# A change to a kernel

A Trainium2 kernel in raw Bass. Each change is traced through the code before it is run; then its result is given, and at the end why.

## The inputs

From the reference program:

~~~python
D_MODEL = 1024
BATCH = 1
SEQ = 512
DEPTH = 2
CHUNK = 64
D_MIX = D_MODEL
A_WIDTH = D_MIX // 4
A_HEADS = 4
A_HEAD_DIM = A_WIDTH // A_HEADS
A_BLOCK = 128
POOL_WINDOWS = (2, 4, 8, 16)
B_WIDTH = D_MIX // 4
B_GROUP_DIM = B_WIDTH // len(POOL_WINDOWS)
C_WIDTH = D_MIX - A_WIDTH - B_WIDTH
C_HEADS = 8
C_HEAD_DIM = C_WIDTH // C_HEADS
ROPE_BASE = 10000.0
IN_COLS = 2 * A_WIDTH + B_WIDTH + 4 * C_WIDTH
D_FF = ((8 * D_MODEL // 3 + 127) // 128) * 128
CONV_WIDTH = 3
EPS = 1e-6
DEPTH_2 = 1
D_RNN = D_MODEL // 2
RNN_BLOCKS = 8
RNN_BLOCK = D_RNN // RNN_BLOCKS
CONV_WIDTH_2 = 4
LRU_C = 8.0
N_HEADS = 8
HEAD_DIM = 64
N_KV = 2
REP = N_HEADS // N_KV
D_ATT = N_HEADS * HEAD_DIM
CMP_LEN = 32
CMP_STRIDE = 16
CMP_HIDDEN = 256
SLC_BLOCK = 64
SLC_TOPK = 16
WINDOW = 512
Q_BLOCK = 64
D_FF_2 = 4 * D_MODEL
NEG = -1e30
FORCED = 1e4
_drawn_inputs = setup_inputs
def setup_inputs(seed=0):
    out = dict(first_inputs(seed))
    for name, value in second_inputs(seed + 1).items():
        if name != "x":
            out[name + "_2"] = value
    return out
def setup_inputs(seed=0):
    import zlib
    import numpy as np
    out = dict(_drawn_inputs(seed))
    spreads = {}
    factors = {'a_vnorm_g': 5.748, 'lru_ba_2': 56.751, 'lru_bx_2': 25.725, 'cmp_pos_k_2': 8.0}
    for name, (base, spread) in spreads.items():
        noise = np.random.default_rng([zlib.crc32(name.encode()), seed]).standard_normal(out[name].shape)
        drawn = base * np.exp(spread * noise) if base else spread * noise
        out[name] = __import__('jax').numpy.asarray(drawn.astype(out[name].dtype))
    for name, factor in factors.items():
        out[name] = (out[name] * factor).astype(out[name].dtype)
    return out
~~~

## The kernel

This version passes the check below. Parts that the changes do not touch are left out, as marked.

~~~python
import numpy as np
import concourse.bass as bass
from concourse import mybir
from contextlib import ExitStack
F32 = mybir.dt.float32
F32R = mybir.dt.float32r
ALU = mybir.AluOpType
ACT = mybir.ActivationFunctionType
AX = mybir.AxisListType
P = 128
S = 512
D = 1024
KT = D // P
# ... lines 14 to 25 left out
RING = 3
# ... lines 27 to 34 left out
FF0 = WO2 + 4
SLABS = FF0 + 2 * NG2
OWN = WO2
# ... lines 38 to 46 left out
PC_RCONV = PC_POSTMLP + 8
# ... lines 48 to 75 left out
def constants():
# ... lines 77 to 96 left out
    for first in range(2):
        for g, w in enumerate(POOL_WINDOWS):
            lag = tb[None, :] - p[:, None]
            cnt = np.minimum(tb + 1, w) if first == 0 else np.full(BANDW, w)
            band[:, first, g] = np.where((lag >= 0) & (lag < w), 1.0 / cnt[None, :], 0.0) - (lag == 0)
# ... lines 102 to 112 left out
def build(nc, weights, ada, params, xin, wsT, bsb_in, bw_in, cst1, cst2, gatew, w2k, w2v_in, lruw, frow_in, yout):
    ctx = ExitStack()
    with ctx:
        top = [16512]
        def at(name, shape, dt, offset):
            return nc.alloc_sbuf_tensor_at(name, shape, dt, offset=offset)
# ... lines 119 to 124 left out
        def sem(name):
            return ctx.enter_context(nc.semaphore(name))
        x = keep("x", [P, KT, S])
        xh = keep("xh", [P, KT, S], F32R)
        xl = keep("xl", [P, KT, S], F32R)
# ... lines 130 to 135 left out
        mod = keep("mod", [P, 48])
# ... lines 137 to 141 left out
        gains = keep("gains", [P, 4, KT])
# ... lines 143 to 187 left out
        t2 = keep("t2", [P, C2_N])
        def c2(name):
            a, w = C2[name]
            return t2[:, a:a + w]
        dup, alibi, slopes, seen = c2("dup"), c2("alibi"), c2("slopes"), c2("seen")
        alibi_c = c2("alibi_c").rearrange("p (i c) -> p i c", c=32)
        gw = keep("gw", [P, KT, 24])
        gwh = keep("gwh", [P, KT, 24], F32R)
        gwl = keep("gwl", [P, KT, 24], F32R)
        w2kp = keep("w2kp", [P, 2, 2, P])
        w2v = keep("w2v", [P, 2, HD])
        lru = keep("lru", [P, 2, 4, P])
        hid = keep("hid", [P, 2, 2, 2, 32])
        hbias = keep("hbias", [P, 4])
        kcT = keep("kcT", [P, 32])
        vcs = keep("vcs", [32, P])
        hraw = keep("hraw", [P, 2, GRP])
        gate_t = keep("gate_t", [24, S])
        gates = keep("gates", [P, NT, 24])
        soft = keep("soft", [P, 4, 18])
        cst = keep("cst", [P, 4, 2 * NT])
        kcv_at = top[0]
        kcv = keep("kcv", [P, 2, S])
        vv = keep("vv", [P, NT, GRP])
        sqb2 = at("sqb2", [P, 2, S], F32, kcv_at)
        nt2 = at("nt2", [P, 2, S], F32, kcv_at + 4096)
        ksw = keep("ksw", [P, 2, S])
        q2 = keep("q2", [P, 4, S])
        gg = keep("gg", [P, 4, S])
        cx = keep("cx", [P, 4, S])
        big = max(top[0], kcv_at + 40960)
        rr = at("rr", [P, 4, S], F32, big)
        ii = at("ii", [P, 4, S], F32, big + 8192)
        mm = at("mm", [P, 4, S], F32, big + 16384)
        kkh = at("kkh", [P, 2, KKW], F32R, big + 24576)
        kkl = at("kkl", [P, 2, KKW], F32R, big + 24576 + size([P, 2, KKW]))
        assert big + 24576 + 2 * size([P, 2, KKW]) <= 229368, big
        att = at("att", [P, 4, S], F32, big)
        pb = at("pb", [P, 3, 2, S], F32, big + 8192)
        tsl = at("tsl", [P, 2, 2, S], F32, big + 20480)
        pt = at("pt", [P, 2, 2, NT, P], F32, big + 28672)
        ptc = at("ptc", [32, 2, S], F32, big + 36864)
        frow = at("frow", [P, D], F32, big + 16384)
        g1row = at("g1row", [P, D], F32, kcv_at + 36864)
        g3row = at("g3row", [P, D], F32, big + 40960)
        adab_tail = at("adab_tail", [P, ADA_SLABS - LAYERS * NG, KT, GRP], F32, big)
        assert big + 45056 <= 229368, big
        ymix = at("ymix", [P, KT, S], F32, big)
        yg = at("yg", [P, KT, S], F32, big + 16384)
        x2sq = at("x2sq", [P, 2, 2, S], F32, kcv_at + 8192)
        ff_at = kcv_at + 8192
        ah2 = at("ah2", [P, 3, 2, S], F32R, ff_at)
# ... lines 240 to 244 left out
        ps = ctx.enter_context(nc.psum_tensor("ps", [P, 8, S], F32))
        def bank(b):
            return ps[:, b, :]
        raw_loaded = [sem(f"raw_loaded{s}") for s in range(RING)]
        hi_made = sem("hi_made")
        slab_split = sem("slab_split")
        late_split = sem("late_split")
# ... lines 252 to 267 left out
        nt_ready, nh_ready, nl_ready = sem("nt_ready"), sem("nh_ready"), sem("nl_ready")
# ... lines 269 to 286 left out
        down_done, ffn_added = sem("down_done"), sem("ffn_added")
        ada_loaded, ada_done, ada_evac = sem("ada_loaded"), sem("ada_done"), sem("ada_evac")
        ada_term, ada_summed = sem("ada_term"), sem("ada_summed")
        xf_ready = sem("xf_ready")
        gains_ready = sem("gains_ready")
        zeroed = sem("zeroed")
        gwh_ready, gw_split = sem("gwh_ready"), sem("gw_split")
        proj2_evac = sem("proj2_evac")
        dup_ready, kkh_ready, kk_split = sem("dup_ready"), sem("kkh_ready"), sem("kk_split")
        gates_sig, gates_ready = sem("gates_sig"), sem("gates_ready")
        hbias_ready, hid_ready = sem("hbias_ready"), sem("hid_ready")
        kcv_ready, kcv_evac = sem("kcv_ready"), sem("kcv_evac")
        hraw_ready, hraw_turned = sem("hraw_ready"), sem("hraw_turned")
        gate_sum, gates_turned, gates_kept = sem("gate_sum"), sem("gates_turned"), sem("gates_kept")
        rnn_low = sem("rnn_low")
        cx_init, cx_mid, cx_done = sem("cx_init"), sem("cx_mid"), sem("cx_done")
        lru_ready, sig_ready, th_ready, sqrt_ready = sem("lru_ready"), sem("sig_ready"), sem("th_ready"), sem("sqrt_ready")
        ix_ready = sem("ix_ready")
        decay_ready, aa_ready, uu_ready, scan_ready, rnn_ready = (sem("decay_ready"), sem("aa_ready"), sem("uu_ready"),
                                                              sem("scan_ready"), sem("rnn_ready"))
        staged2, s2_done, sc_done, exp_done, rs_ready, p_ready = (sem("staged2"), sem("s2_done"), sem("sc_done"),
                                                                 sem("exp_done"), sem("rs_ready"), sem("p_ready"))
        cmp_step = sem("cmp_step")
# ... lines 310 to 316 stand in the diff
        x2sq_ready, x2sd_ready, r2_ready, r2_diag = sem("x2sq_ready"), sem("x2sd_ready"), sem("r2_ready"), sem("r2_diag")
        rl_ready, ab_ready, ah2_ready, act2_split = sem("rl_ready"), sem("ab_ready"), sem("ah2_ready"), sem("act2_split")
        down2_done, y2_added = sem("down2_done"), sem("y2_added")
        stored = sem("stored")
        block = ctx.enter_context(nc.Block())
        tensor_counts = (ada_done,)
        scalar_counts = (rl_ready, ah2_ready)
        vector_counts = (ada_evac, ada_summed, up_scaled, conv_done, ffn_added, a_ready, act_split, y2_added, act2_split, ab_ready)
        def past(eng, s, n):
            eng.wait_ge(s, n + 1)
        def col(i, n=1):
            return prm[:, i:i + n] if isinstance(i, int) else prm[:, bass.ds(i, n)]
        def cols(t, i, n):
            return t[:, i:i + n] if isinstance(i, int) else t[:, bass.ds(i, n)]
        ws_f = ws[:, :, :].rearrange("p a b -> p (a b)")
        mix_bank = (0, 4, 2, 6)
        s_units = ((0,), (1, 3), (2,))
        s_banks = ((0, 1), (4, 5), (6, 7), (4, 5))
        s_cols = (0, 0, 0, 384)
        soffs = (0, 512, 1024, 896)
        mean_bank = (3, 3, 3, 2)
        halves = (slice(0, HD), slice(HD, P))
        UNITS = 4 * 9
# ... lines 340 to 346 left out
        def _(sp):
# ... lines 348 to 350 left out
            def cols_dram(n):
                return weights[n, :, :] if isinstance(n, int) else weights[bass.ds(n, 1), :, :].rearrange("a p c -> p (a c)")
# ... lines 353 to 356 left out
                sp.dma_start(x[:, 2 * i:2 * i + 2, :], xin[:, 2 * i:2 * i + 2, :]).then_inc(x_loaded[i], 16)
            sp.dma_start(raw[:, 0, half:SLABW], weights[0, :, half:SLABW]).then_inc(raw_loaded[0], 16)
            sp.dma_start(x[:, 4:KT, :], xin[:, 4:KT, :]).then_inc(x_loaded[2], 16)
            load(1, 1)
            load(2, 2)
            sp.dma_start(ws[:, :, :], wsT).then_inc(ws_loaded, 16)
            with sp.Fori(1, SLABS // RING) as i:
                for s in range(RING):
                    load(i * RING + s, s)
            for n in range(SLABS // RING * RING, SLABS):
                load(n, n % RING)
            for o in range(KT):
                b = half_of(o)
                sp.wait_ge(x2_ready, KT + o + 1)
                sp.dma_start(yout[:, b, :], x[:, b, :]).then_inc(stored, 16)
            sp.wait_ge(stored, 16 * KT)
        @block.gpsimd
        def _(pool):
            def low(n, s):
                pool.wait_ge(hi_made, n + 1)
                pool.tensor_tensor(wl[:, s, :], raw[:, s, :], wh[:, s, :].bitcast(F32), ALU.subtract).then_inc(late_split, 1)
            for n in range(OWN, OWN + 3):
                low(n, n % RING)
# ... lines 380 to 390 stand in the diff
                    low(i * RING + s, s)
            for n in range(SLABS // RING * RING, SLABS):
                low(n, n % RING)
        @block.tensor
        def _(pe):
            pe.sem_inc(slab_used, RING)
            for s in tensor_counts:
                pe.sem_inc(s, 1)
            def product(out, w_hi, w_lo, m_hi, m_lo, start, stop):
                pe.matmul(out, w_hi, m_hi, start=start, stop=False)
                pe.matmul(out, w_hi, m_lo, start=False, stop=False)
                return pe.matmul(out, w_lo, m_hi, start=False, stop=stop)
# ... lines 403 to 409 stand in the diff
                    pe.wait_ge(*(ready or split(n)))
                order = [(m, i) for m in ms for i in range(len(kts))]
                if fresh is not None or free is not None:
                    order.sort(key=lambda o: o[1])
                for m, i in order:
                    if first and m == 0 and i == 0:
                        pe.wait_ge(first_split, 1)
                    if first and m == 0 and i == KT // 2:
                        pe.wait_ge(*split(n))
                    if fresh is not None and m == 0:
                        pe.wait_ge(fresh[0], fresh[1] + i + 1)
                    kt = kts[i]
                    w = slice(kt * GRP + m * P, kt * GRP + m * P + P)
                    last = product(bank(b0 + m), wh[:, s, w], wl[:, s, w], xh[:, kt, :], xl[:, kt, :],
                                   start and i == 0, stop and i == len(kts) - 1)
                    if half is not None and m == 0 and i == len(kts) - 1:
                        last.then_inc(half, 1)
                    elif free is not None and m == 1 and i < len(kts) - 1:
                        last.then_inc(free, 1)
                if stop and ms[-1] == 1:
                    last.then_inc(slab_used, 1)
            def slab_tm(n, s, b0):
                pe.wait_ge(*split(n))
                for i in range(NT):
                    out = ps[:, b0 + i // 2, (i % 2) * GRP:(i % 2 + 1) * GRP]
                    tok = slice(i * P, (i + 1) * P)
                    for kt in range(KT):
                        w = slice(kt * GRP, (kt + 1) * GRP)
                        last = product(out, xh[:, kt, tok], xl[:, kt, tok], wh[:, s, w], wl[:, s, w], kt == 0, kt == KT - 1)
# ... lines 439 to 464 left out
            for l in range(LAYERS):
# ... lines 466 to 471 left out
                for c in range(W_IN):
                    if c >= 3:
                        evacuated(c - 3)
                    if c in fm_slabs:
                        slab_fm(n0 + c, c % RING, 2 * (c % 3), fresh=(nl_ready, l * 2 * KT) if c == 0 else None,
                                first=c == 0 and l == 0)
# ... lines 478 to 585 left out
                def up(j, n, s, fresh=None):
                    past(pe, up_scaled, l * 4 * NG + j * 4 - 2 if fresh is None else l * 4 * NG)
                    slab_fm(n, s, 0, fresh, ready=(slab_split, n + 1))
# ... lines 589 to 591 left out
                    slab_fm(n + 1, (s + 1) % RING, 2, ready=(slab_split, n + 2))
                def down(j, par, n, s):
                    past(pe, act_split, l * 2 * NG + j * 2 + 2)
                    pe.wait_ge(slab_split, n + 1)
# ... lines 596 to 604 left out
                up(0, n0 + MLP0, MLP0 % RING, fresh=(nl_ready, l * 2 * KT + KT))
# ... lines 606 to 615 left out
            def turn_x(half, t, b):
                for i in range(4):
                    last = pe.transpose(ps[:, b, i * P:(i + 1) * P], x[:, 4 * half + i, tokens(t)], ident)
                last.then_inc(xt_done, 1)
# ... lines 620 to 631 left out
            def project(c, ms=(0, 1)):
# ... lines 633 to 639 left out
                else:
                    slab_fm(n, n % RING, 2 * (c % 2), fresh=(nl_ready, 4 * KT) if c == 0 else None, ms=ms)
# ... lines 642 to 704 left out
            for kt in range(KT):
                last = product(ps[0:24, 4, :], gwh[:, kt, :], gwl[:, kt, :], xh[:, kt, :], xl[:, kt, :], kt == 0, kt == KT - 1)
# ... lines 707 to 784 left out
            def out_tokens(n, f, i, kts, start, stop):
                s = n % RING
                for c, kt in enumerate(kts):
                    w = slice((kt % 4) * S, (kt % 4 + 1) * S)
                    last = product(bank(NT * f + i), xh[:, kt, tokens(i)], xl[:, kt, tokens(i)], wh[:, s, w], wl[:, s, w],
# ... lines 790 to 825 left out
                pe.wait_ge(r2_diag, t + 1)
                turned_over((0, 1, 2, 3, 4, 5), (t,))
            turned_over((6, 7), (0, 1))
            pe.wait_ge(r2_diag, 3)
            turned_over(range(KT), (2,))
            pe.wait_ge(r2_diag, 4)
            for kt in range(KT):
                turn_x2(kt, 3).then_inc(xt_done, 1)
            def up2(g, n, s, fresh=None):
                past(pe, rl_ready, g * 2)
                slab_fm(n, s, 0, fresh)
            def down2_part(o, par, s, start, stop):
                i, f = divmod(o, 2)
                for kt in range(2):
                    w = slice(kt * D + f * S, kt * D + f * S + S)
                    last = product(bank(2 + o % 4), ah2[:, par, kt, tokens(i)], al2[:, par, kt, tokens(i)], wh[:, s, w], wl[:, s, w],
                                   start and kt == 0, stop and kt == 1)
                return last
            def down2(g, par, n, s):
                past(pe, act2_split, g * 2 + 2)
                pe.wait_ge(*split(n))
                past(pe, y2_added, g * 8)
                for o in range(KT):
                    if o >= 4:
# ... lines 850 to 855 stand in the diff
                    up2(it * 3 + (1 + v), n, (FF0 + 1 + 2 * v) % RING)
                    down2(it * 3 + v, v, n + 1, (FF0 + 2 + 2 * v) % RING)
            for g in range(NG2 - 3, NG2):
                n = FF0 - 1 + 2 * g
                up2(g, n, n % RING)
                if g < NG2 - 1:
                    down2(g - 1, (g - 1) % 3, n + 1, (n + 1) % RING)
            last_two = ((NG2 - 2, SLABS - 2), (NG2 - 1, SLABS - 1))
            def last_part(o, which):
                g, n = last_two[which]
                return down2_part(o, g % 3, n % RING, which == 0, which == 1)
            past(pe, act2_split, 2 * NG2 - 2)
            pe.wait_ge(*split(SLABS - 2))
            past(pe, y2_added, KT * (NG2 - 2))
            for o in range(4):
                last_part(o, 0)
            past(pe, act2_split, 2 * NG2)
            pe.wait_ge(*split(SLABS - 1))
            for o in range(4):
                last_part(o, 1).then_inc(down2_done, 1)
            for o in range(4, KT):
                past(pe, y2_added, KT * (NG2 - 2) + o - 3)
                last_part(o, 0)
                last_part(o, 1).then_inc(down2_done, 1)
        @block.scalar
        def _(act):
# ... lines 882 to 885 left out
            def high(n, s, third):
                act.wait_ge(raw_loaded[s], third * 16 + 16)
                act.activation(wh[:, s, :], raw[:, s, :], ACT.Copy).then_inc(hi_made, 1)
# ... lines 889 to 892 left out
            def square(nk, i, buf, src, th, gain=1.0):
                if i >= 2:
                    act.wait_ge(sq_added, th * (KT - 2) + max(1, i - 2))
                act.activation(buf[:, i % 2, :], src[:, i, :], ACT.Square, scale=gain).then_inc(sq_ready, 1)
            def root(th):
                act.wait_ge(sum_done, th + 1)
                act.activation(std[:, :], bank(7), ACT.Sqrt, bias=eps[:, :], scale=1.0 / D).then_inc(std_ready, 1)
            def root_tokens(th):
                act.wait_ge(sum_done, th + 1)
                act.activation(inv_tok[:, 0, :], ps[:, 7, 0:NT], ACT.Sqrt, bias=eps[:, :], scale=1.0 / D).then_inc(std_ready, 1)
            def flatten(n):
                act.dma_start(rows[n, :].rearrange("(k p) -> p k", p=P), gains[:, n, :], allow_slow_non_contiguous=True).then_inc(row_moved, 16)
# ... lines 905 to 907 left out
            def highs(sk, buf, shift):
                for i in range(KT):
                    act.wait_ge(nt_ready, (sk - 2 * LAYERS) * KT + i + 1)
                    act.activation(xh[:, i, :], buf[:, i % 2, :], ACT.Identity, bias=mod[:, shift + i:shift + i + 1])\
                       .then_inc(nh_ready, 1)
            def high_x(i, gain):
                act.activation(xh[:, i, :], x[:, i, :], ACT.Copy, scale=gain).then_inc(nh_ready, 1)
            half = SLABW // 2
            act.wait_ge(first_loaded, 16)
            act.activation(wh[:, 0, 0:half], raw[:, 0, 0:half], ACT.Copy).then_inc(first_hi, 1)
            act.wait_ge(params_loaded, 16)
            for i in range(KT):
                if i in (0, 2, 4):
                    act.wait_ge(x_loaded[i // 2], 16)
                if i == 4:
                    act.wait_ge(raw_loaded[0], 16)
                    act.activation(wh[:, 0, half:SLABW], raw[:, 0, half:SLABW], ACT.Copy).then_inc(hi_made, 1)
# ... lines 925 to 930 left out
            for l in range(LAYERS):
# ... lines 932 to 947 left out
                act.activation(rtok[:, :], ps[:, 7, 0:NT], ACT.Copy).then_inc(rt_ready, 1)
                act.wait_ge(rt_ready, l + 1)
                def evacuate_tokens(c):
                    used(n0 + c)
                    for i in range(NT):
                        src = ps[:, 2 * (c % 3) + i // 2, (i % 2) * GRP:(i % 2 + 1) * GRP]
                        dst = va[:, i, :] if c == 1 else xb[:, i, :] if c == 2 else vr[:, i, (c - 7) * GRP:(c - 6) * GRP]
                        last = act.activation(dst, src, ACT.Gelu_apprx_tanh if c == 1 else ACT.Copy, scale=rtok[:, i:i + 1])
# ... lines 956 to 962 left out
                act.activation(vss[:, 1, :], vss[:, 0, :], ACT.Sqrt, bias=eps[:, :], scale=1.0 / GRP).then_inc(vstd_ready, 1)
                for c in range(2, W_IN):
# ... lines 965 to 974 left out
                    if c == 3 and l == 0:
                        act.activation(silu_c[:, :], col(PC_C, KT), ACT.Silu).then_inc(silu_c_ready, 1)
                        act.wait_ge(lru_step, 1)
                        act.activation(lru_c[:, 1, :], lru_c[:, 0, :], ACT.Exp, scale=-1.0).then_inc(lru_exp, 1)
# ... lines 979 to 985 left out
                    if c == 8:
                        for pair in range(2):
                            act.wait_ge(pool_ready, l * 2 + pair + 1)
                            act.activation(pooled[:, pair, :], bank(6 + pair), ACT.Copy).then_inc(pooled_ready, 1)
                for j in range(2):
                    act.wait_ge(ya_ready, l * 2 + j + 1)
                    act.activation(xh[:, j, :], ya[:, j, :], ACT.Copy).then_inc(mix_hi, 1)
                for j in range(2):
                    act.wait_ge(yb_ready, l * 2 + j + 1)
                    act.activation(xh[:, 2 + j, :], bank(2 + j), ACT.Copy, scale=col(l * PC_LN + (PC_L + 10 + j))).then_inc(mix_hi, 1)
                def keep_values(p):
                    act.wait_ge(pv_done, l * 4 + p + 1)
                    act.activation(y[:, p, :], bank(2), ACT.Copy).then_inc(y_evac, 1)
# ... lines 999 to 1005 left out
                def deviation(p):
                    act.wait_ge(var_ready, l * 4 + p + 1)
                    act.activation(k[:, p, :], bank(6 + p % 2), ACT.Sqrt, bias=eps[:, :]).then_inc(gsd_ready, 1)
                def high_gated(p):
                    act.wait_ge(gm_ready, l * 4 + p + 1)
                    act.activation(xh[:, 4 + p, :], y[:, p, :], ACT.Copy).then_inc(mix_hi, 1)
# ... lines 1012 to 1027 left out
                def ada_load(a):
                    past(act, ada_summed, a)
                    act.dma_start(adab[:, :, :].rearrange("p k c -> p (k c)"),
                                  ada[a, :, :] if isinstance(a, int) else ada[bass.ds(a, 1), :, :].rearrange("a p c -> p (a c)")).then_inc(ada_loaded, 16)
# ... lines 1032 to 1054 left out
                def conv_tap(r, j):
                    c = l * PC_CONVN + j * 16 + (PC_CONV + r * 4)
                    past(act, up_scaled, l * 4 * NG + j * 4 + r + 1)
                    act.activation(cv[:, r, :], upb[:, r, :], ACT.Identity, bias=col(c + 3), scale=col(c + 2)).then_inc(cv_init, 1)
                def mlp_step(j, base, thirds, c, par):
# ... lines 1060 to 1070 left out
                    for r in range(2):
                        past(act, a_ready, l * 2 * NG + j * 2 + r + 1)
                        act.activation(ah[:, par, r, :], ab[:, r, :], ACT.Copy).then_inc(ah_ready, 1)
# ... lines 1074 to 1100 left out
            act.activation(inv_tok[:, 3, :], inv_tok[:, 2, :], ACT.Sqrt, bias=eps[:, :], scale=1.0 / D).then_inc(std_ready, 1)
            act.wait_ge(gains_ready, 2)
            flatten(1)
            highs(4, nt2, shift=0)
            act.wait_ge(tables_loaded, 16 * 9)
            act.activation(gwh[:, :, :], gw[:, :, :], ACT.Copy).then_inc(gwh_ready, 1)
# ... lines 1107 to 1110 left out
            def keep_projection(c):
                used(PROJ[c])
                b0 = 2 * (c % 2)
                for m in range(2):
                    if c == 0:
                        last = act.activation(kcv[:, m, :], bank(b0 + m), ACT.Copy)
                    elif c == 1:
                        last = act.activation(ksw[:, m, :], bank(b0 + m), ACT.Copy)
                    elif c == 2:
                        last = act.activation(vv[:, 2 * m:2 * m + 2, :], ps[:, b0 + m, :].rearrange("p (i d) -> p i d", i=2), ACT.Copy)
                    elif c in (3, 4):
                        i = 2 * (c - 3) + m
                        act.activation(cx[:, i, :], bank(b0 + m), ACT.Identity, bias=col(PC_RCONV + 5 * i + 4),
                                       scale=col(PC_RCONV + 5 * i + 3)).then_inc(cx_init, 1)
                    elif c in (5, 6):
                        last = act.activation(gg[:, 2 * (c - 5) + m, :], bank(b0 + m), ACT.Gelu_apprx_tanh)
                    else:
                        last = act.activation(q2[:, 2 * (c - 7) + m, :], bank(b0 + m), ACT.Copy, scale=-HD ** -0.5)
                if c not in (3, 4):
                    last.then_inc(proj2_evac, 1)
            def recurrent_sigmoids(which, tiles):
                for i in tiles:
                    n = 4 * which + i
                    act.wait_ge(lru_ready, n + 1)
                    act.activation((rr, ii)[which][:, i, :], bank(4 + n % 2), ACT.Sigmoid, bias=col((PC_BA, PC_BX)[which] + i))\
                       .then_inc(sig_ready, 1)
            def keep_hidden(kv):
                used(CMP[2 * kv + 1])
                act.activation(hraw[0:2 * CMPC, kv, :], ps[0:2 * CMPC, 6, 0:GRP], ACT.Copy).then_inc(hraw_ready, 1)
            def hidden(kv):
                act.wait_ge(hraw_turned, kv + 1)
                for m in range(2):
                    act.activation(hbias[:, 2 * kv + m:2 * kv + m + 1], ps[:, 7, m * P + POS_COL:m * P + POS_COL + 1], ACT.Copy)\
                       .then_inc(hbias_ready, 1)
                act.wait_ge(hbias_ready, 2 * kv + 2)
                for m in range(2):
                    for g in range(2):
                        act.activation(hid[:, kv, m, g, 0:N_CMP], ps[:, 7, m * P + g * CMPC:m * P + g * CMPC + N_CMP],
                                       ACT.Gelu_apprx_tanh, bias=hbias[:, 2 * kv + m:2 * kv + m + 1]).then_inc(hid_ready, 1)
# ... lines 1150 to 1156 left out
            for kv in range(2):
                for g in range(2):
                    act.wait_ge(dup_ready, 2 * kv + g + 1)
                    act.activation(kkh[0:HD, kv, KKG * g:KKG * g + S], ps[0:HD, 4 + 2 * kv + g, :], ACT.Copy)
                    act.activation(kkh[HD:P, kv, KKG * g:KKG * g + S - 1], ps[HD:P, 4 + 2 * kv + g, 1:S], ACT.Copy)
                    act.activation(kkh[:, kv, KKG * g + S:KKG * g + S + 31:2], col(PC_POS + 16 * kv, 16), ACT.Copy).then_inc(kkh_ready, 1)
# ... lines 1163 to 1176 left out
            for i in range(4):
                act.activation(mm[:, i, :], rr[:, i, :], ACT.Tanh, scale=lru_c[:, 5, i:i + 1]).then_inc(th_ready, 1)
            after(CMP[1])
            act.wait_ge(th_ready, 4)
            for i in range(4):
                act.activation(rr[:, i, :], rr[:, i, :], ACT.Exp, scale=lru_c[:, 4, i:i + 1]).then_inc(decay_ready, 1)
            for i in range(4):
                act.activation(mm[:, i, :], mm[:, i, :], ACT.Sqrt, scale=-1.0).then_inc(sqrt_ready, 1)
# ... lines 1185 to 1202 left out
            act.activation(std[:, :], bank(6), ACT.Sqrt, bias=eps[:, :], scale=2.0 / D).then_inc(std4_ready, 1)
            hidden(1)
            over_partitions(g3row, 3)
            def stage(r):
                for g in range(2):
                    act.activation(tsl[:, r % 2, g, :], alibi, ACT.Copy, scale=slopes[:, r + 4 * g:r + 4 * g + 1]).then_inc(staged2, 1)
            def exps(U):
                v = U % 9
                if v < 8:
                    w = (v % 4 + 1) * P
                    for g in range(2):
                        act.wait_ge(sc_done, unit_signals(U) - (1 - g))
                        at = 2 * v + g
                        act.activation(pb[:, U % 3, g, 0:w], pb[:, U % 3, g, 0:w], ACT.Exp, bias=soft[:, 0, at:at + 1], scale=-1.0,
                                       accum_out=soft[:, 1, at:at + 1]).then_inc(exp_done, 1)
                else:
                    act.wait_ge(sc_done, unit_signals(U))
                    act.activation(pb[:, U % 3, :, 0:P], pb[:, U % 3, :, 0:P], ACT.Exp, scale=-1.0).then_inc(exp_done, 1)
            def keep_turned(U):
# ... lines 1222 to 1225 left out
                if v < 8:
                    w = (v % 4 + 1) * P
                    act.activation(pt[:, U % 2, :, 0:v % 4 + 1, :], ps[:, 4:6, 0:w].rearrange("p g (j t) -> p g j t", t=P), ACT.Copy)                       .then_inc(pt_evac, 1)
                else:
                    act.activation(ptc[0:N_CMP, :, :], ps[0:N_CMP, 4:6, :], ACT.Copy).then_inc(pt_evac, 1)
            def heads_out(r):
                act.wait_ge(values_used, 9 * r + 9)
                act.activation(att[:, r, :], bank(6 + r % 2), ACT.Copy).then_inc(att_evac, 1)
# ... lines 1234 to 1238 left out
            act.activation(kcT[:, 0:N_CMP], ps[:, 7, 0:N_CMP], ACT.Copy).then_inc(kcv_evac, 1)
            act.activation(vcs[0:N_CMP, :], ps[0:N_CMP, 7, P:2 * P], ACT.Copy).then_inc(kcv_evac, 1)
            for U in range(UNITS):
# ... lines 1242 to 1247 left out
                if U in (5, 6, 7, 10):
                    i = (5, 6, 7, 10).index(U)
                    act.wait_ge(nt4_ready, i + 1)
                    act.activation(xh[:, i, :], gg[:, i, :], ACT.Copy).then_inc(nh4_ready, 1)
# ... lines 1252 to 1263 left out
            act.activation(std[:, :], bank(7), ACT.Sqrt, bias=eps[:, :], scale=2.0 / D).then_inc(std4_ready, 1)
            for i in range(4):
                act.wait_ge(nt4_ready, 4 + i + 1)
                act.activation(xh[:, 4 + i, :], nt2[:, i % 2, :], ACT.Copy).then_inc(nh4_ready, 1)
# ... lines 1268 to 1270 left out
                act.activation(sqb2[:, t % 2, :], bank(NT * f + t), ACT.Square, accum_out=tn[:, f, t:t + 1]).then_inc(ysq_ready, 1)
            def y_deviation(t):
                if t < 3:
                    act.wait_ge(yw_done, t + 1)
                else:
                    used(WO2 + 3)
                y_square(1, t)
                act.wait_ge(ysq_ready, 4 + t + 1)
                act.wait_ge(y_part, 1)
                act.activation(tn[:, 2, t:t + 1], tn[:, 1, t:t + 1], ACT.Sqrt, bias=tn[:, 0, 4 + t:5 + t], scale=1.0 / D).then_inc(ysd_ready, 1)
            def x2_deviation(t):
                act.wait_ge(x2_ready, 2 * t + 2)
                act.activation(x2sq[:, t % 2, :, :], x[:, t:t + NT + 1:NT, :], ACT.Square, accum_out=tn[:, 3, t:t + 1]).then_inc(x2sq_ready, 1)
                act.wait_ge(x2sq_ready, t + 1)
                act.activation(tn[:, 3, 4 + t:5 + t], tn[:, 3, t:t + 1], ACT.Sqrt, bias=eps[:, :], scale=1.0 / D).then_inc(x2sd_ready, 1)
            for n in (WO2, WO2 + 1):
                used(n)
                after(n)
            used(WO2 + 2)
            for t in range(NT):
                y_square(0, t)
            y_deviation(0)
            for t in range(1, NT):
                y_deviation(t)
                x2_deviation(t - 1)
# ... lines 1296 to 1302 stand in the diff
                used(n)
                past(act, ab_ready, g * 2)
                past(act, ah2_ready, g * 2)
                for r in range(2):
                    act.activation(rl[:, r, :], bank(r), ACT.Relu).then_inc(rl_ready, 1)
                for r in range(2):
                    past(act, rl_ready, g * 2 + r + 1)
                    act.activation(ah2[:, par, r, :], rl[:, r, :], ACT.Square).then_inc(ah2_ready, 1)
                if n_s is not None:
                    high(n + RING, n_s, thirds)
            relu_step(0, FF0, (FF0 + RING) // RING, FF0 % RING, 0)
            with act.Fori(0, (NG2 - 1) // 3 - 1) as it:
                for v in range(3):
                    c = FF0 + 1 + 2 * v
                    n = it * 6 + c
                    relu_step(it * 3 + (1 + v), n, it * 2 + (c + RING) // RING, c % RING, (1 + v) % 3)
                    used(n + 1)
                    high(n + 1 + RING, (c + 1) % RING, it * 2 + (c + 1 + RING) // RING)
            for g in range(NG2 - 3, NG2):
                n = FF0 - 1 + 2 * g
                relu_step(g, n, (n + RING) // RING, n % RING if n + RING < SLABS else None, g % 3)
                if g < NG2 - 1:
                    used(n + 1)
                    after(n + 1)
            for t in range(NT):
# ... lines 1328 to 1333 left out
                act.activation(tn[:, 2, 4 + t:5 + t], tn[:, 1, 4 + t:5 + t], ACT.Sqrt, bias=tn[:, 0, 4 + t:5 + t], scale=1.0 / D).then_inc(ysd_ready, 1)
        @block.vector
        def _(dve):
# ... lines 1337 to 1376 left out
            def low_x(sk, gain, tiles=tuple(range(KT))):
                for i in tiles:
                    dve.wait_ge(nh_ready, sk * KT + i + 1)
                    dve.scalar_tensor_tensor(xl[:, i, :], x[:, i, :], gain(i), xh[:, i, :].bitcast(F32), ALU.mult, ALU.subtract)\
                       .then_inc(nl_ready, 1)
            def normalise(sk, buf, gain, shift, by):
                def low(i):
                    dve.wait_ge(nh_ready, sk * KT + i + 1)
                    dve.scalar_tensor_tensor(xl[:, i, :], buf[:, i % 2, :], mod[:, shift + i:shift + i + 1],
                                             xh[:, i, :].bitcast(F32), ALU.add, ALU.subtract).then_inc(nl_ready, 1)
                for i in range(KT):
                    if i >= 2:
                        dve.wait_ge(nl_ready, sk * KT + i - 1)
                    dve.scalar_tensor_tensor(buf[:, i % 2, :], x[:, i, :], gain(i), by, ALU.mult, ALU.mult).then_inc(nt_ready, 1)
                    if i >= 1:
                        low(i - 1)
                low(KT - 1)
# ... lines 1394 to 1404 left out
            def ada_out(a):
                past(dve, ada_done, a + 1)
                dve.tensor_tensor(cols(mod, a * 2, 2), ps[:, 7, 0:2], col(a * 2 + PC_ADAB, 2), ALU.add).then_inc(ada_evac, 1)
            def low_slab(n, s):
                dve.wait_ge(hi_made, n + 1)
                dve.tensor_tensor(wl[:, s, :], raw[:, s, :], wh[:, s, :].bitcast(F32), ALU.subtract).then_inc(slab_split, 1)
            half = SLABW // 2
            dve.wait_ge(first_hi, 1)
            dve.tensor_tensor(wl[:, 0, 0:half], raw[:, 0, 0:half], wh[:, 0, 0:half].bitcast(F32), ALU.subtract).then_inc(first_split, 1)
            low_x(0, lambda i: col(PC_L + i), range(4))
            dve.wait_ge(hi_made, 1)
            dve.tensor_tensor(wl[:, 0, half:SLABW], raw[:, 0, half:SLABW], wh[:, 0, half:SLABW].bitcast(F32), ALU.subtract)\
               .then_inc(slab_split, 1)
            low_x(0, lambda i: col(PC_L + i), range(4, KT))
            low_slab(1, 1)
            for i in range(1, KT - 1):
                add_square(0, 0, i, sqb)
            low_slab(2, 2)
            dve.wait_ge(ws_loaded, 16)
            dve.memset(ws[HD:P, :, 0:HD], 0.0).then_inc(constants_set, 1)
            for l in range(LAYERS):
                n0 = l * LAYER_SLABS
                def ahead(c):
                    low_slab(n0 + c + RING, (c + RING) % RING)
# ... lines 1429 to 1491 left out
                def centre(p):
                    dve.wait_ge(mean_ready, l * 4 + p + 1)
                    dve.tensor_tensor(y[:, p, :], y[:, p, :], bank(mean_bank[p]), ALU.subtract).then_inc(yc_ready, 1)
# ... lines 1495 to 1505 left out
                def low_gated(p):
                    dve.wait_ge(mix_hi, l * 8 + p + 5)
                    dve.tensor_tensor(xl[:, 4 + p, :], y[:, p, :], xh[:, 4 + p, :].bitcast(F32), ALU.subtract).then_inc(mix_split, 1)
                decayed(0)
                for j in range(2):
                    dve.wait_ge(mix_hi, l * 8 + j + 3)
                    dve.scalar_tensor_tensor(xl[:, 2 + j, :], bank(2 + j), col(l * PC_LN + (PC_L + 10 + j)),
                                             xh[:, 2 + j, :].bitcast(F32), ALU.mult, ALU.subtract).then_inc(mix_split, 1)
                decayed(1)
                for j in range(2):
                    dve.wait_ge(mix_hi, l * 8 + j + 1)
                    dve.tensor_tensor(xl[:, j, :], ya[:, j, :], xh[:, j, :].bitcast(F32), ALU.subtract).then_inc(mix_split, 1)
# ... lines 1518 to 1545 left out
                def turned_low(tiles):
                    low_x(l * 2 + 1, lambda i: col(l * PC_LN + (PC_L + 16 + i)), tiles)
# ... lines 1548 to 1559 left out
                turned_low(range(6))
                add_mixed(6)
                add_mixed(7)
                turned_low((6, 7))
# ... lines 1564 to 1590 left out
                def gate_low(j, par, r):
                    dve.wait_ge(ah_ready, l * 2 * NG + j * 2 + r + 1)
                    dve.tensor_tensor(al[:, par, r, :], ab[:, r, :], ah[:, par, r, :].bitcast(F32), ALU.subtract).then_inc(act_split, 1)
# ... lines 1594 to 1613 left out
                with dve.Fori(0, (NG - 1) // 2) as it:
                    for v in range(2):
# ... lines 1616 to 1626 left out
                        low_slab(n + 1, MLP0 % RING)
                        ada_sum(l * NG + j, adab, l * NG + j + 1)
                        low_slab(n + 2, (MLP0 + 1) % RING)
# ... lines 1630 to 1633 left out
                        low_slab(n + 3, (MLP0 + 2) % RING)
# ... lines 1635 to 1638 left out
                def next_norm(o):
# ... lines 1640 to 1643 left out
                    if o == 5:
                        low_slab(n0 + LAYER_SLABS + 1, (LAYER_SLABS + 1) % RING)
                low_slab(n0 + LAYER_SLABS, LAYER_SLABS % RING)
                add_down(NG - 1, n0 + (LAYER_SLABS - 1), next_norm)
                if l == 0:
                    for i in range(1, KT - 1):
                        add_square(l * 2 + 2, l * 2 + 2, i, sqb)
                    low_slab(n0 + LAYER_SLABS + 2, (LAYER_SLABS + 2) % RING)
            past(dve, ada_evac, LAYERS * NG)
            def fold(n, scale, g):
                dve.scalar_tensor_tensor(gains[:, n, :], mod[:, scale:scale + KT], 1.0, col(g, KT), ALU.add, ALU.mult).then_inc(gains_ready, 1)
            for n, (scale, g) in enumerate(((8, PC_PREMIX), (16, PC_POSTMIX), (32, PC_PREMLP))):
                fold(n, scale, g)
            dve.wait_ge(gains_ready, 1)
            dve.tensor_tensor(gains[:, 0, :], gains[:, 0, :], col(PC_FINAL, KT), ALU.mult).then_inc(gains_ready, 1)
# ... lines 1659 to 1675 left out
            normalise(4, nt2, lambda i: gains[:, 0, i:i + 1], shift=0, by=bank(6))
            def token_major(half, b0):
                dve.wait_ge(xt_done, 4 * half + 4)
# ... lines 1679 to 1684 left out
            dve.tensor_tensor(gwl[:, :, :], gw[:, :, :], gwh[:, :, :].bitcast(F32), ALU.subtract).then_inc(gw_split, 1)
            def low2(i):
                low_slab(B2 + i, (B2 + i) % RING)
# ... lines 1688 to 1696 left out
            for kv in range(2):
                for g in range(2):
                    dve.wait_ge(kkh_ready, 2 * kv + g + 1)
                    b = 4 + 2 * kv + g
                    dve.tensor_tensor(kkl[0:HD, kv, KKG * g:KKG * g + S], ps[0:HD, b, :], kkh[0:HD, kv, KKG * g:KKG * g + S].bitcast(F32), ALU.subtract)
                    dve.tensor_tensor(kkl[HD:P, kv, KKG * g:KKG * g + S - 1], ps[HD:P, b, 1:S], kkh[HD:P, kv, KKG * g:KKG * g + S - 1].bitcast(F32), ALU.subtract)
                    dve.tensor_tensor(kkl[:, kv, KKG * g + S:KKG * g + S + 31:2], col(PC_POS + 16 * kv, 16), kkh[:, kv, KKG * g + S:KKG * g + S + 31:2].bitcast(F32),
                                      ALU.subtract).then_inc(kk_split, 1)
# ... lines 1705 to 1759 left out
            def attention_norm():
# ... lines 1761 to 1763 left out
                def low4(i):
                    dve.wait_ge(nh4_ready, 4 + i + 1)
                    dve.tensor_tensor(xl[:, 4 + i, :], nt2[:, i % 2, :], xh[:, 4 + i, :].bitcast(F32), ALU.subtract).then_inc(nl4_ready, 1)
                for i in range(4):
                    if i >= 2:
                        dve.wait_ge(nl4_ready, i - 1)
                    dve.scalar_tensor_tensor(nt2[:, i % 2, :], att[:, i, :], col(PC_NATT + i), rstd[:, :], ALU.mult, ALU.mult)\
# ... lines 1771 to 1774 left out
            def minima(U):
# ... lines 1776 to 1781 left out
                if v < 8:
                    w = (v % 4 + 1) * P
                    for g in range(2):
                        at = 2 * v + g
                        dve.memset(soft[:, 3, at:at + 1], 0.0)
                        dve.tensor_tensor_reduce(out=pb[:, U % 3, g, 0:w], in0=ps[:, 2 * (U % 2) + g, 0:w], in1=tsl[:, r % 2, g, S - w:S],
                                                 scale=1.0, scalar=3e38, op0=ALU.add, op1=ALU.min,
                                                 accum_out=soft[:, 0, at:at + 1]).then_inc(sc_done, 1)
                else:
# ... lines 1791 to 1800 left out
                    dve.tensor_tensor(blocks(U), blocks(U), over_blocks(cst[:, 0, :]), ALU.subtract).then_inc(sc_done, 1)
# ... lines 1802 to 1838 left out
                dve.wait_ge(ysd_ready, t + 1)
                dve.reciprocal(tn[:, 2, 4 + t:5 + t], tn[:, 2, t:t + 1]).then_inc(yi_ready, 1)
                dve.wait_ge(yi_ready, t + 1)
                dve.wait_ge(yg_ready, 4 + t + 1)
                for f in range(2):
                    b = NT * f + t
                    dve.scalar_tensor_tensor(x[:, b, :], yg[:, b, :], tn[:, 2, 4 + t:5 + t], x[:, b, :], ALU.mult, ALU.add).then_inc(x2_ready, 1)
            def second_scale(t):
                dve.wait_ge(x2sd_ready, t + 1)
                dve.reciprocal(tn[:, 1, 4 + t:5 + t], tn[:, 3, 4 + t:5 + t]).then_inc(r2_ready, 1)
                dve.wait_ge(r2_ready, t + 1)
                dve.tensor_scalar(rstd[:, tokens(t)], ident, tn[:, 1, 4 + t:5 + t], None, ALU.mult).then_inc(r2_diag, 1)
            dve.wait_ge(row_moved, 32)
            dve.wait_ge(xf_ready, 8)
            for t in range(NT):
                y_gained(0, t)
            dve.tensor_scalar(tn[:, 0, 4:8], tn[:, 0, 0:4], 1.0 / D, EPS, ALU.mult, ALU.add).then_inc(y_part, 1)
            y_gained(1, 0)
            residual(0)
            for t in range(1, NT):
                y_gained(1, t)
                residual(t)
                second_scale(t - 1)
            second_scale(3)
# ... lines 1863 to 1875 stand in the diff
                past(dve, act2_split, g * 2)
                past(dve, rl_ready, g * 2 + r + 1)
                dve.tensor_tensor(ab2[:, r, :], rl[:, r, :], rl[:, r, :], ALU.mult).then_inc(ab_ready, 1)
            def relu_low(g, par, r):
                past(dve, ab_ready, g * 2 + r + 1)
                past(dve, ah2_ready, g * 2 + r + 1)
                dve.tensor_tensor(al2[:, par, r, :], ab2[:, r, :], ah2[:, par, r, :].bitcast(F32), ALU.subtract).then_inc(act2_split, 1)
            def add_down2(g, n, between):
                for o in range(KT):
                    if o < KT - 1:
                        dve.wait_ge(down2_done, g * (KT - 1) + o + 1)
                    else:
                        dve.wait_ge(slab_used, n + 1 + RING)
                    dve.tensor_tensor(ymix[:, o, :], ymix[:, o, :], bank(2 + o % 4), ALU.add).then_inc(y2_added, 1)
                    between(o)
            for r in range(2):
                relu_square(0, r)
            for r in range(2):
                relu_low(0, 0, r)
            with dve.Fori(0, NG2 // 3 - 1) as it:
                for v in range(3):
                    def activation(o):
                        if o in (1, 2):
                            relu_square(it * 3 + (1 + v), o - 1)
                        if o in (3, 4):
                            relu_low(it * 3 + (1 + v), (1 + v) % 3, o - 3)
                    add_down2(it * 3 + v, it * 6 + (FF0 + 2 + 2 * v), activation)
            for g in range(NG2 - 3, NG2 - 1):
                def activation(o):
                    if o in (1, 2):
                        relu_square(g, o - 1)
                    if o in (3, 4):
                        relu_low(g, g % 3, o - 3)
                add_down2(g - 1, FF0 + 2 * g, activation)
# ... lines 1910 to 2051 left out
~~~

## The check

Each version is built for the chip and then run in the instruction-level simulator with its race detector on. The run must end, and the outputs must be finite and agree with the reference within bounds. A version can fail by a data race, a semaphore race, a deadlock, NaN or inf, wrong values, a read of memory that it has not written, or a refusal by the build. The simulator fills memory that was never written with NaN and refuses most reads of bytes that still belong to an earlier tile.

## Change 1, to the kernel above

~~~diff
--- before.py
+++ after.py
@@ -310,7 +310,7 @@
         t_done, pt_evac, values_used, att_evac = sem("t_done"), sem("pt_evac"), sem("values_used"), sem("att_evac")
         sq4_ready, sq4_used, std4_ready, rstd4_ready = sem("sq4_ready"), sem("sq4_used"), sem("std4_ready"), sem("rstd4_ready")
         nt4_ready, nh4_ready, nl4_ready = sem("nt4_ready"), sem("nh4_ready"), sem("nl4_ready")
-        xt_done = sem("xt_done")
+        xt_done, nt_odd = sem("xt_done"), sem("nt_odd")
         row_moved = sem("row_moved")
         yw_done, yg_ready, ysq_ready, y_part = sem("yw_done"), sem("yg_ready"), sem("ysq_ready"), sem("y_part")
         ysd_ready, yi_ready, x2_ready = sem("ysd_ready"), sem("yi_ready"), sem("x2_ready")
@@ -380,11 +380,12 @@
             for i in range(4):
                 pool.wait_ge(nh4_ready, i + 1)
                 pool.tensor_tensor(xl[:, i, :], gg[:, i, :], xh[:, i, :].bitcast(F32), ALU.subtract).then_inc(rnn_low, 1)
-            first = -(-(OWN + 3) // RING)
             low(OWN + 3, (OWN + 3) % RING)
             pool.wait_ge(nt4_ready, 8)
             pool.memset(ymix[:, :, :], 0.0).then_inc(zeroed, 1)
-            for n in range(OWN + 4, first * RING):
+            low(FF0, FF0 % RING)
+            first = -(-(FF0 + 2) // RING)
+            for n in range(FF0 + 2, first * RING):
                 low(n, n % RING)
             with pool.Fori(first, SLABS // RING) as i:
                 for s in range(RING):
@@ -403,7 +404,9 @@
             def split(n):
                 if isinstance(n, int) and n < OWN:
                     return slab_split, n + 1
-                return late_split, n + (1 - OWN)
+                if isinstance(n, int) and n <= FF0:
+                    return late_split, n + (1 - OWN)
+                return late_split, n - OWN
             def slab_fm(n, s, b0, fresh=None, half=None, kts=tuple(range(KT)), start=True, stop=True, first=False, free=None, ready=None,
                         ms=(0, 1)):
                 if not first:
@@ -850,6 +853,7 @@
                         past(pe, y2_added, g * 8 + o - 3)
                     down2_part(o, par, s, True, True).then_inc(down2_done if o < KT - 1 else slab_used, 1)
             up2(0, FF0, FF0 % RING, fresh=(nl_ready, 5 * KT))
+            pe.wait_ge(slab_split, OWN + 1)
             with pe.Fori(0, NG2 // 3 - 1) as it:
                 for v in range(3):
                     n = it * 6 + (FF0 + 1 + 2 * v)
@@ -1296,7 +1300,14 @@
             x2_deviation(3)
             after(WO2 + 2)
             for i in range(KT):
-                act.wait_ge(nt_ready, KT + i + 1)
+                if i % 2 == 0:
+                    act.wait_ge(nt_ready, KT + i // 2 + 1)
+                else:
+                    act.wait_ge(xt_done, KT + i + 1)
+                    if i >= 2:
+                        act.wait_ge(nl_ready, 5 * KT + i - 1)
+                    act.activation(nt2[:, 1, :], bank(i), ACT.Identity, bias=mod[:, 24 + i:25 + i], scale=gains[:, 2, i:i + 1]).then_inc(nt_odd, 1)
+                    act.wait_ge(nt_odd, i // 2 + 1)
                 act.activation(xh[:, i, :], nt2[:, i % 2, :], ACT.Copy).then_inc(nh_ready, 1)
             after(FF0 - 1)
             def relu_step(g, n, thirds, n_s, par):
@@ -1863,13 +1874,16 @@
             def turned_low(i):
                 dve.wait_ge(nh_ready, 5 * KT + i + 1)
                 dve.tensor_tensor(xl[:, i, :], nt2[:, i % 2, :], xh[:, i, :].bitcast(F32), ALU.subtract).then_inc(nl_ready, 1)
-            for i in range(KT):
+            for i in range(0, KT, 2):
                 dve.wait_ge(xt_done, KT + i + 1)
                 if i >= 2:
                     dve.wait_ge(nl_ready, 5 * KT + i - 1)
-                dve.tensor_scalar(nt2[:, i % 2, :], bank(i), gains[:, 2, i:i + 1], mod[:, 24 + i:25 + i], ALU.mult, ALU.add).then_inc(nt_ready, 1)
-                if i >= 1:
+                dve.tensor_scalar(nt2[:, 0, :], bank(i), gains[:, 2, i:i + 1], mod[:, 24 + i:25 + i], ALU.mult, ALU.add).then_inc(nt_ready, 1)
+                if i >= 2:
                     turned_low(i - 1)
+                if i == 4:
+                    low_slab(FF0 + 1, (FF0 + 1) % RING)
+                turned_low(i)
             turned_low(KT - 1)
             dve.wait_ge(zeroed, 2)
             def relu_square(g, r):
~~~

### Trace

1. The diff, hunk by hunk.
 - A new semaphore, `nt_odd`.
 - Pool: `low(FF0)` is explicit, slab FF0+1 is skipped, and `first` is recomputed. Touches `wl`, `raw`, `wh` and `late_split`.
 - `split(n)`: counts above FF0 drop by one.
 - Tensor queue: `pe.wait_ge(slab_split, OWN + 1)` after `up2(0, FF0, ...)`.
 - Scalar queue: odd tiles of `nt2` are made from PSUM bank i, with waits on `xt_done` and `nl_ready`; even tiles wait on `nt_ready` at half the count.
 - Vector queue: only even tiles are written, `low_slab(FF0 + 1, ...)` runs at i = 4, and the `turned_low` order changes.

2. Pool counts. `OWN = WO2` and `FF0 = WO2 + 4`, so slabs OWN to OWN+3 bring `late_split` to 4 and `low(FF0)` to 5. FF0+2 brings 6. For FF0 the new `split` gives FF0+1-OWN = 5, and for FF0+2 it gives FF0+2-OWN = 6. Each later slab adds one. `first*RING` is at least FF0+2, so the static ranges and the Fori cover FF0+2 onward once each. The counts agree.

3. Slab FF0+1. Is it waited for? In trip it=0, v=0, `up2` uses n = FF0+1 and waits for `late_split` 5, which says nothing about FF0+1. The added `pe.wait_ge(slab_split, OWN + 1)` stands before the Fori. Vector has split slabs 0 to OWN-1, giving OWN, and `low_slab(FF0+1)` makes OWN+1. That closes it for the whole loop.

4. Can `low_slab(FF0+1)` hang? It needs `hi_made` at FF0+2. The scalar line `after(WO2 + 2)` stands before the tile loop; slab WO2+2+RING is FF0+1. The body of `after` is left out, but the relu steps use `high(n + RING, ...)` after `used(n)`, and the passing pool code needed FF0+1 high-split from that sequence too. Scalar needs nothing from i = 4 to get there. No cycle appears. Pool's next write to that `wl` slot, for FF0+4, is behind `hi_made`, behind `used(FF0+1)`, behind the PE, which waited for the vector split.

5. The tile loop on vector.
 - i=0: waits `xt_done` KT+1, writes `nt2[:, 0]`, then `turned_low(0)`.
 - i=2: waits `nl_ready` 5KT+1, writes, then `turned_low(1)` and `turned_low(2)`.
 - i=4: waits 5KT+3, writes, then `turned_low(3)`, the slab, `turned_low(4)`.
 - i=6: waits 5KT+5, writes, then `turned_low(5)`, `turned_low(6)`; after the loop `turned_low(7)`.
 There are eight `nl_ready` increments in ascending tile order.

6. The tile loop on scalar. i=0 waits `nt_ready` KT+1; i=2, 4 and 6 wait KT+2, KT+3 and KT+4, matching vector's four increments. i=1 needs no slot wait; i=3 waits `nl_ready` 5KT+2, i=5 5KT+4, i=7 5KT+6, each meaning the previous odd tile's `turned_low` has finished. `nt_odd` reaches 1, 2, 3, 4 and is waited on as `i // 2 + 1`, so the same-engine read of `nt2[:, 1]` is covered. Vector's i=2 depends on `nh_ready` 5KT+1 and 5KT+2, which scalar makes without needing vector's later steps. No deadlock.

7. First scalar write to `nt2[:, 1]`. The last prior reader is vector's `low4(3)`, which increments `nl4_ready`. Scalar has waited on `x2_ready` from vector instructions later in that in-order queue, the last through `x2_deviation(3)`. No unordered reader is seen here.

8. Operands. Scalar may read PSUM, and Identity with [P,1] bias and scale is a form already used by `conv_tap`. Each odd bank is waited for through `xt_done` KT+i+1, raised by `turn_x2(kt, 3).then_inc(xt_done, 1)`. Scalar takes odd banks and vector even ones, so these two engines do not meet in a bank.

9. Who writes those banks next? `up2(0, FF0, FF0 % RING, fresh=(nl_ready, 5 * KT))` calls `slab_fm(n, s, 0, fresh)`, so m=0 writes bank 0 and m=1 writes bank 1. With `fresh`, `order.sort(key=lambda o: o[1])` gives (0,0), (1,0), (0,1), (1,1) and so on. The wait is under `if fresh is not None and m == 0:`. Thus (0,0) waits for `nl_ready` 5KT+1, and (1,0) starts writing bank 1 with no further wait.

10. Does `nl_ready` 5KT+1 imply that bank 1 has been read? Before the change vector read bank 1 at i=1 and only then issued `turned_low(0)`, because the low part trailed by one tile. Now `turned_low(0)` follows tile 0 directly and depends only on scalar's `nh_ready` for tile 0. Scalar's `act.activation(nt2[:, 1, :], bank(i), ...)` with i=1 comes after that increment. Nothing carries its completion into 5KT+1.

11. Can another PE wait order it? `past(pe, rl_ready, g * 2)` for g=0 needs 1, met by the initial `sem_inc`. `split(FF0)` needs `late_split` 5, from pool after `hi_made` FF0+1, raised before the tile loop. `xt_done` runs from PE to scalar. The first PE wait that covers the read is `nl_ready` 5KT+2 at (0,1), after (1,0) has written bank 1. So the scalar read and the PE write are unordered. They use the same bank and quadrants; the Trainium skill's PSUM page says that a TensorE write against a ScalarE read there raises a collision and must be guarded by semaphore.

12. Other banks. Bank 0 is read by vector before `turned_low(0)`, so it is safe. Banks 2 to 5 are first written by `down2` in the Fori, after all eight fresh waits of `up2`; those imply every odd read. Only bank 1 is exposed.

13. Ranking. Slab counts, slot reuse and progress all close. The missing order on bank 1 is present on every schedule, since no semaphore chain joins the two accesses, and the race detector should report it before values are compared. The forecast is a data race between the (1,0) matmul of `up2(0, ...)` and scalar's tile-1 activation.

Verdict before the run: it fails with a data race (chance of passing: 4 in 100).

### Result

The version failed with a data race.

~~~text
PsumBankConflict: PSUM bank conflict (core 0): PE WRITE(ps) and the earlier Activation READ(ps) both use PSUM bank 1, partitions 0-31, and nothing orders them: the earlier instruction is Activation instruction #767 and engine PE is only synchronized with Activation instructions through #766.
Prior Instruction I-7695 : ACT Activation wait:S[xt_done]>=10 out=[dt.float32@nt2_112_set+512:[[1024, 128], [1, 512]]] in=[dt.float32@ps_set+512:[[4096, 128], [1, 512]], dt.float32@mod_57_set+25:[[48, 128], [1, 1]], dt.float32@gains_63_set+17:[[32, 128], [1, 1]], 0] func=ActivationFunctionType.Identity  update:S[nt_odd]++1
Current Instruction I-5338 :  PE Matmult out=[dt.float32@ps_set+512:[[4096, 128], [1, 512]]] in=[dt.float32r@xh_50_set:[[4096, 128], [1, 512]], dt.float32r@wh_52_set+4224:[[6144, 128], [1, 128]]] start_tensor_calc=True stop_tensor_calc=False tile_size=(128, 128) tile_position=(0, 0) 
~~~

## Trying a fix

Steps 9 to 11 found this. The message's ACT read of bank 1, waiting `xt_done` 10, is tile 1's `nt2[:, 1, :]` activation; the PE write is `up2(0, ...)` at (1,0). A repair must make PE wait for that read's own signal, `nt_odd` 1.

~~~diff
--- before.py
+++ after.py
@@ -853,4 +853,5 @@
                         past(pe, y2_added, g * 8 + o - 3)
                     down2_part(o, par, s, True, True).then_inc(down2_done if o < KT - 1 else slab_used, 1)
+            pe.wait_ge(nt_odd, 1)
             up2(0, FF0, FF0 % RING, fresh=(nl_ready, 5 * KT))
             pe.wait_ge(slab_split, OWN + 1)
~~~

The activation that reads bank 1 raises `nt_odd` to 1, so every bank-1 matmul now follows it. It needs only `xt_done` 10, raised earlier in PE's own queue, so no cycle arises. Later `nt_odd` increments are ordered after the first. Banks 2 to 5 stay behind all eight `nl_ready` waits. The main remaining risk is a second fault around `low_slab(FF0 + 1, ...)`, likely resting on the left-out loader and `after`; their counts appear to close. Chance of passing: 88 in 100.

The patched version passed the check.

The pass confirms that `pe.wait_ge(nt_odd, 1)` orders the read before the write in the simulator; the patched version was not run on a chip. It cures the fault and keeps the whole change. It gives up letting the (0,0) matmuls on bank 0 run before that read; a wait inside `slab_fm` before (1,0) would keep this. "It needs only `xt_done` 10" is false: in scalar's queue `act.wait_ge(nt_ready, KT + i // 2 + 1)` for tile 0 also comes first. Vector raises that count after `xt_done` KT+1, which PE also raises before `up2(0, ...)`, so progress still holds. "A repair must make PE wait for that read's own signal" is also too strict: a wait for `nl_ready` 5*KT+2 before (1,0) would follow the read as well, through scalar's `nh_ready` for tile 1.

## Why change 1 failed

With no barrier between, PE must wait for a value that follows the last read of each bank and quadrant it is about to write; `if fresh is not None and m == 0:` gives the second output no wait of its own. Before change 1 vector read bank 1 ahead of its `turned_low(0)`, so 5*KT+1 covered it.

A chip is exposed too: the PSUM page of the Trainium skill says a TensorE write and a ScalarE read on one bank and quadrant at once raise `PSUM_COLLISION`, and the hardware does not arbitrate. Whether the two would overlap in time on a chip is not run.

The trace in hindsight. The forecast of the trace was right, and steps 9 to 11 decided it. Step 6 is incomplete: vector's i=2 also needs `nh_ready` 5*KT+3 for `turned_low(2)`, which scalar makes once `nt_ready` is KT+2, raised earlier in the same pass, so progress still holds. Steps 4 and 7 rested partly on lines left out (`after`, the earlier readers of `nt2`); the failing run stops at bank 1 and so does not settle step 4. The patched version keeps the slab counts of steps 2 and 3 and both tile loops, so its pass supports those steps, and the progress and slot reuse of steps 4 to 7, in the simulator.

To carry over. When a PSUM read moves to another engine, or a low-part step is issued earlier, list each bank that the next product writes and check that the semaphore value it waits for still follows the last read of that bank, including the second output whose matmul has no wait of its own.
